# A change to a kernel

A Trainium2 kernel in Tile. Each change is traced through the code before it is run; then its result is given, and at the end why.

## The inputs

From the reference program:

~~~python
D_MODEL = 1024
BATCH = 1
SEQ = 256
DEPTH = 2
HEAD_DIM = 64
BLOCK = 128
A_GROUPS = ((128, 1), (512, 4), (2048, 16))
A_HEADS = 12
A_W = A_HEADS * HEAD_DIM
B_Q_HEADS = 16
B_KV_HEADS = 2
B_WINDOW = 128
B_QW = B_Q_HEADS * HEAD_DIM
B_KVW = B_KV_HEADS * HEAD_DIM
C_HEADS = 8
C_KEY_DIM = 64
C_VAL_DIM = 128
C_CHUNK = 128
C_QK = C_HEADS * C_KEY_DIM
C_V = C_HEADS * C_VAL_DIM
N_BRANCH = 3
D_FF = 2816
ROPE_THETA = 10000.0
LN_EPS = 1e-5
ALPHA = (2.0 * DEPTH) ** 0.25
BETA = (8.0 * DEPTH) ** -0.25
IN_SPLITS = (A_W, A_W, A_W, A_W, A_W, A_W, A_W, A_W, A_W, B_QW, B_KVW, B_KVW, C_QK, C_QK, C_V, C_V, N_BRANCH * D_MODEL)
V_COLS = (2, 5, 8, 11, 14)
IN_COLS = sum(IN_SPLITS)
kernel_name = 'hybrid_dilated_swa_retention_macaron_deepnorm'
_drawn_inputs = setup_inputs
def setup_inputs(seed: int = 0) -> dict:
    key = jax.random.key(seed)
    ks = jax.random.split(key, 20)
    f32 = jnp.float32
    def nrm(k, shape, scale):
        return jax.random.normal(k, shape, f32) * scale
    x = jax.random.normal(ks[0], (BATCH, SEQ, D_MODEL), f32)
    offsets = jax.random.randint(ks[1], (BATCH, 1), 0, 4096, dtype=jnp.int32)
    positions = (jnp.arange(SEQ, dtype=jnp.int32)[None, :] + offsets).astype(jnp.int32)
    col_scale = jnp.concatenate([jnp.full((n,), BETA if i in V_COLS else 1.0, f32) for i, n in enumerate(IN_SPLITS)])
    w_in = nrm(ks[2], (DEPTH, D_MODEL, IN_COLS), D_MODEL ** -0.5) * col_scale
    gate_bias = nrm(ks[3], (DEPTH, N_BRANCH * D_MODEL), 0.02)
    attn_sinks = nrm(ks[4], (DEPTH, B_Q_HEADS), 0.5)
    w_proj_a = nrm(ks[5], (DEPTH, A_W, D_MODEL), BETA * A_W ** -0.5)
    w_proj_b = nrm(ks[6], (DEPTH, B_QW, D_MODEL), BETA * B_QW ** -0.5)
    w_proj_c = nrm(ks[7], (DEPTH, C_V, D_MODEL), BETA * C_V ** -0.5)
    w_out = nrm(ks[8], (DEPTH, D_MODEL, D_MODEL), BETA * D_MODEL ** -0.5)
    ffn1_up = nrm(ks[9], (DEPTH, D_MODEL, 2 * D_FF), D_MODEL ** -0.5)
    ffn1_down = nrm(ks[10], (DEPTH, D_FF, D_MODEL), BETA * D_FF ** -0.5)
    ffn2_up = nrm(ks[11], (DEPTH, D_MODEL, 2 * D_FF), D_MODEL ** -0.5)
    ffn2_down = nrm(ks[12], (DEPTH, D_FF, D_MODEL), BETA * D_FF ** -0.5)
    ln1_g = 1.0 + nrm(ks[13], (DEPTH, D_MODEL), 0.02)
    ln1_b = nrm(ks[14], (DEPTH, D_MODEL), 0.02)
    ln2_g = 1.0 + nrm(ks[15], (DEPTH, D_MODEL), 0.02)
    ln2_b = nrm(ks[16], (DEPTH, D_MODEL), 0.02)
    ln3_g = 1.0 + nrm(ks[17], (DEPTH, D_MODEL), 0.02)
    ln3_b = nrm(ks[18], (DEPTH, D_MODEL), 0.02)
    return {'x': x, 'positions': positions, 'w_in': w_in, 'gate_bias': gate_bias, 'attn_sinks': attn_sinks,
            'w_proj_a': w_proj_a, 'w_proj_b': w_proj_b, 'w_proj_c': w_proj_c, 'w_out': w_out,
            'ffn1_up': ffn1_up, 'ffn1_down': ffn1_down, 'ffn2_up': ffn2_up, 'ffn2_down': ffn2_down,
            'ln1_g': ln1_g, 'ln1_b': ln1_b, 'ln2_g': ln2_g, 'ln2_b': ln2_b, 'ln3_g': ln3_g, 'ln3_b': ln3_b}
def setup_inputs(seed=0):
    import zlib
    import numpy as np
    out = dict(_drawn_inputs(seed))
    spreads = {}
    factors = {'gate_bias': 64.0, 'attn_sinks': 25.19, 'w_proj_a': 4.295, 'w_proj_b': 4.003}
    for name, (base, spread) in spreads.items():
        noise = np.random.default_rng([zlib.crc32(name.encode()), seed]).standard_normal(out[name].shape)
        drawn = base * np.exp(spread * noise) if base else spread * noise
        out[name] = __import__('jax').numpy.asarray(drawn.astype(out[name].dtype))
    for name, factor in factors.items():
        out[name] = (out[name] * factor).astype(out[name].dtype)
    return out
~~~

## The kernel

This version passes the check below. Parts that the changes do not touch are left out, as marked.

~~~python
import math
from collections import deque
from contextlib import ExitStack
import numpy as np
import concourse.bass as bass
import concourse.tile as tile
from concourse import mybir
F32 = mybir.dt.float32
F32R = mybir.dt.float32r
I32 = mybir.dt.int32
AF = mybir.ActivationFunctionType
OP = mybir.AluOpType
PS = bass.MemoryType.PSUM
S, D, DEPTH, DFF = 256, 1024, 2, 2816
NA, HB, HC = 12, 16, 8
ALPHA = float(np.float32((2.0 * DEPTH) ** 0.25))
EPS = float(np.float32(1e-5))
NEG = -1e30
AW = 768
OFF_QB = 9 * AW
OFF_KB = OFF_QB + 1024
OFF_CQ = OFF_KB + 256
OFF_CK = OFF_CQ + 512
OFF_CV = OFF_CK + 512
OFF_CG = OFF_CV + 1024
OFF_G = OFF_CG + 1024
PI_ORDER = np.concatenate([np.arange(0, S, 2), np.arange(1, S, 2)])
def up_cols(j):
    return np.concatenate([np.arange(256 * j, 256 * j + 256), DFF + np.arange(256 * j, 256 * j + 256)])
def a_cols(part, s):
    return part * AW + 256 * s + np.arange(256)
def mixer_chunks():
    out = []
    for n in range(2):
        out.append(("bq", n, OFF_QB + 512 * n + np.arange(512)))
    out.append(("bkv", 0, np.concatenate([OFF_KB + np.arange(256), a_cols(8, 0)])))
    for s in range(3):
        for g in range(3):
            out.append(("aqk", (s, g), np.concatenate([a_cols(3 * g, s), a_cols(3 * g + 1, s)])))
        out.append(("av12", s, np.concatenate([a_cols(2, s), a_cols(5, s)])))
        if s == 1:
            out.append(("av3", 1, np.concatenate([a_cols(8, 1), a_cols(8, 2)])))
    out.append(("cq", 0, OFF_CQ + np.arange(512)))
    out.append(("ck", 0, OFF_CK + np.arange(512)))
    for n in range(2):
        out.append(("cg", n, OFF_CG + 512 * n + np.arange(512)))
    for n in range(2):
        out.append(("cv", n, OFF_CV + 512 * n + np.arange(512)))
    return out
def k_groups(kt):
    r = kt % 4
    return ([(0, r)] if r else []) + [(k, 4) for k in range(r, kt, 4)]
def plan():
    out = []
    std = lambda n: 512 * n + np.arange(512)
    def ffn(w):
        for j in range(11):
            out.append((w + "_up", "up", j, up_cols(j), 8))
        for n in range(2):
            out.append((w + "_down", "down", n, std(n), 22))
    ffn("ffn1")
    for kind, arg, cols in mixer_chunks():
        out.append(("w_in", kind, arg, cols, 8))
    for b, (w, kt) in enumerate((("w_proj_a", 6), ("w_proj_b", 8), ("w_proj_c", 8))):
        for n in range(2):
            out.append(("w_in", "gate", (b, n), OFF_G + 1024 * b + std(n), 8))
        for n in range(2):
            out.append((w, "proj", (b, n), std(n), kt))
    for n in range(2):
        out.append(("w_out", "out", n, std(n), 8))
    ffn("ffn2")
    return out
def unit_order():
    p = plan()
    units, outs = [], []
    for c, (_, kind, _, _, kt) in enumerate(p):
# ... lines 77 to 84 left out
    pos = PI_ORDER
# ... lines 86 to 99 left out
def decay():
    f = np.float32
    h = np.arange(HC, dtype=f)
    lg = np.log1p(-np.exp2(f(-5.0) - h))
    i = np.arange(256, dtype=f)
    rel = i[None, :] - np.arange(128, dtype=f)[:, None]
    t = np.exp(lg[:, None, None] * np.maximum(rel, f(0.0)))
    t = np.where(rel >= 0, t, f(0.0)) * f(0.125)
    return np.ascontiguousarray(t.transpose(1, 0, 2)).astype(f)
class Kernel:
    PREP = 3
    STAGE = 3
    def __init__(self, ctx, tc, a):
        self.tc, self.nc, self.a = tc, tc.nc, a
        self.ctx = ctx
        pool = lambda n, **k: ctx.enter_context(tc.tile_pool(name=n, **k))
        self.per = pool("per", bufs=1)
        self.wst = pool("wst", bufs=self.STAGE)
        self.whl = pool("whl", bufs=4)
        self.sml = pool("sml", bufs=4)
        self.acc = pool("acc", bufs=4, space=PS)
        self.pt = pool("pt", bufs=2, space=PS)
        self.p1 = pool("p1", bufs=1, space=PS)
        self.tasks, self.fresh = [[], []], []
        self.waiting = deque()
        self.fast = False
        self.now = 0
    def start(self, gen):
        self.fresh.append(gen)
    def queue(self, gen):
        self.waiting.append((self.now + 2, gen))
    def tick(self, half):
        alive = []
        for g in self.tasks[half]:
            try:
                next(g)
                alive.append(g)
            except StopIteration:
                pass
        if self.waiting and self.waiting[0][0] <= self.now and (half == 1 or self.fast):
            g = self.waiting.popleft()[1]
            next(g)
            alive.append(g)
        self.tasks[half] = alive + self.fresh
        self.fresh = []
        self.now += 1
    def busy(self):
        return self.waiting or self.fresh or self.tasks[0] or self.tasks[1]
    def drain(self):
        while self.busy():
            self.tick(0)
            self.tick(1)
# ... lines 152 to 163 left out
        for c, k, n, _ in self.units:
# ... lines 165 to 169 left out
    def dma_until(self, u):
        while self.dma_next <= min(u, len(self.units) - 1):
            _, _, n, off = self.units[self.dma_next]
            t = self.wst.tile([128, 4, 512], F32, name="ws")
            w = self.a["w"]
            src = bass.AP(tensor=w.tensor, offset=w.offset + off, ap=[[n * 512, 128], [1, n * 512]])
            if self.dma_next:
                self.nc.sync.dma_start(t[:, :n].rearrange("p k n -> p (k n)"), src)
            else:
                for k in range(n):
                    src = bass.AP(tensor=w.tensor, offset=w.offset + off + 512 * k, ap=[[n * 512, 128], [1, 512]])
                    self.nc.sync.dma_start(t[:, k], src)
            self.staged[self.dma_next] = t
            self.dma_next += 1
    def hi_until(self, u):
        while self.hi_next <= min(u, len(self.units) - 1):
            v = self.hi_next
            n = self.units[v][2]
            self.dma_until(v)
            wh = self.whl.tile([128, 4, 512], F32R, name="wh")
            wl = self.whl.tile([128, 4, 512], F32R, name="wl")
            self.ready[v] = (wh, wl)
            if v:
                self.nc.scalar.activation(wh[:, :n], self.staged[v][:, :n], AF.Copy)
            self.hi_next += 1
    def lo_until(self, u):
        self.hi_until(u)
        while self.lo_next <= min(u, len(self.units) - 1):
            v = self.lo_next
            n = self.units[v][2]
            ws = self.staged.pop(v)
            wh, wl = self.ready[v]
            if v:
                self.nc.vector.tensor_tensor(wl[:, :n], ws[:, :n], wh[:, :n].bitcast(F32), op=OP.subtract)
            else:
                for k in range(n):
                    self.split(wh[:, k], wl[:, k], ws[:, k])
            self.lo_next += 1
            self.dma_until(v + self.STAGE)
    def mm_unit(self, u, t):
        nc = self.nc
        c, k0, n, _ = self.units[u]
        ch = self.chunks[c]
        self.fast = ch["kind"] in ("cq", "ck", "cg", "cv") or len(self.waiting) > 0 and self.waiting[0][1].__name__ == "b_item"
        if ch["ps"][t] is None:
            ch["ps"][t] = self.acc.tile([128, 512], F32, name="acc")
        ps = ch["ps"][t]
        wh, wl = self.ready[u]
        if ch["kind"] == "gate" and ch["arg"][1] == 0 and k0 == 0 and t == 0:
            self.drain()
            self.queue_yT(ch["arg"][0], 6 if ch["arg"][0] == 0 else 8)
        ch["left"][t] -= 1
        parts = self.lhs(ch, t)
        for c0, c1, f in parts:
            for k in range(n):
                h, l = f(k0 + k)
                first = k0 + k == 0 and c0 == 0
                last = ch["left"][t] == 0 and k == n - 1
                kw = dict(skip_group_check=len(parts) > 1)
                nc.tensor.matmul(ps[:, c0:c1], l, wh[:, k, c0:c1], start=first, stop=False, **kw)
                nc.tensor.matmul(ps[:, c0:c1], h, wl[:, k, c0:c1], start=False, stop=False, **kw)
                nc.tensor.matmul(ps[:, c0:c1], h, wh[:, k, c0:c1], start=False, stop=last, **kw)
        if ch["left"][t] == 0:
            getattr(self, "done_" + ch["kind"])(ch, t, ps)
            ch["ps"][t] = None
    def lhs(self, ch, t):
        kind = ch["kind"]
        def nat(hi, lo):
            return lambda k: (hi(k)[:, 128 * t:128 * t + 128], lo(k)[:, 128 * t:128 * t + 128])
        def perm(v):
            return v.rearrange("p (a c) -> p c a", c=2)[:, t]
        if kind == "down":
            f = nat(lambda k: self.hT[0][:, k, :], lambda k: self.hT[1][:, k, :])
        elif kind == "proj":
            y = self.yT[ch["arg"][0]]
            f = nat(lambda k: y[k // 4][0][:, k % 4, :], lambda k: y[k // 4][1][:, k % 4, :])
        elif kind == "out":
            y = self.mT
            f = nat(lambda k: y[k // 4][0][:, k % 4, :], lambda k: y[k // 4][1][:, k % 4, :])
        else:
            f = nat(lambda k: self.xT[0][:, k, :], lambda k: self.xT[1][:, k, :])
            p = lambda k: (perm(self.xT[0][:, k, :]), perm(self.xT[1][:, k, :]))
            if kind in ("aqk", "av12", "av3"):
                f = p
            elif kind == "bkv":
                return [(0, 256, f), (256, 512, p)]
        return [(0, 512, f)]
    def setup(self):
        nc, a = self.nc, self.a
        self.x = [self.per.tile([128, 1024], F32, name=f"x{t}") for t in range(2)]
        for t in range(2):
            nc.scalar.dma_start(self.x[t], a["x"][128 * t:128 * t + 128])
        self.dma_until(self.STAGE - 1)
        self.ident = self.per.tile([128, 128], F32, name="ident")
        nc.scalar.dma_start(self.ident, a["ident"])
        self.xT = [self.per.tile([128, 8, 256], F32R, name=f"xT{i}") for i in range(2)]
        self.mask = self.per.tile([128, 1280], F32, name="mask")
        self.g = self.per.tile([128, 1024], F32, name="gain")
        self.b = self.per.tile([128, 1024], F32, name="bias")
        self.sink = self.per.tile([128, DEPTH, HB], F32, name="sink")
        self.nhalf = self.per.tile([128, 4], F32, name="nhalf")
        nc.vector.memset(self.nhalf, -0.5)
        self.cos = self.per.tile([128, 4, 32], F32, name="cos")
        self.sin = self.per.tile([128, 4, 64], F32, name="sin")
        self.st = [self.per.tile([128, 2, 6], F32, name=f"st{t}") for t in range(2)]
    def late_setup(self):
        nc, a = self.nc, self.a
        nc.scalar.dma_start(self.mask, a["mask"])
        sk = a["attn_sinks"]
        nc.scalar.dma_start(self.sink, bass.AP(tensor=sk.tensor, offset=sk.offset, ap=[[0, 128], [HB, DEPTH], [1, HB]]))
        with ExitStack() as c:
            p = c.enter_context(self.tc.tile_pool(name="trig", bufs=1))
            pos = p.tile([128, 4], I32, name="pos")
            nc.scalar.dma_start(pos, a["pos"])
            inv = p.tile([128, 32], F32, name="inv")
            iv = a["inv"]
            nc.scalar.dma_start(inv, bass.AP(tensor=iv.tensor, offset=iv.offset, ap=[[0, 128], [1, 32]]))
            pf = p.tile([128, 4], F32, name="pf")
            nc.vector.tensor_copy(pf, pos)
            ang = p.tile([128, 4, 32], F32, name="ang")
            for j in range(4):
                nc.vector.tensor_scalar(ang[:, j], inv, pf[:, j:j + 1], None, op0=OP.mult)
            n = p.tile([128, 4, 32], F32, name="n")
            nc.vector.tensor_scalar(n, ang, float(1.0 / (2.0 * math.pi)), None, op0=OP.mult)
            nc.vector.tensor_scalar(n, n, 12582912.0, None, op0=OP.add)
            nc.vector.tensor_scalar(n, n, 12582912.0, None, op0=OP.subtract)
            rest = 2.0 * math.pi
            for bits in (7, 7, 7, 24):
                e = math.floor(math.log2(rest))
                q = 2.0 ** (e - bits + 1)
                part = round(rest / q) * q if bits == 24 else math.floor(rest / q) * q
                rest -= part
                nc.vector.scalar_tensor_tensor(ang, n, -float(part), ang, op0=OP.mult, op1=OP.add)
            lim = 3.1415925
            nc.vector.tensor_scalar(ang, ang, lim, -lim, op0=OP.min, op1=OP.max)
            nc.scalar.activation(self.sin[:, :, 32:64], ang, AF.Sin)
            neg = p.tile([128, 4, 32], F32, name="neg")
            nc.vector.tensor_scalar(neg, ang, -1.0, None, op0=OP.mult)
            nc.vector.tensor_tensor(ang, ang, neg, op=OP.max)
            nc.vector.tensor_scalar(ang, ang, -1.0, math.pi / 2.0, op0=OP.mult, op1=OP.add)
            nc.scalar.activation(self.cos, ang, AF.Sin)
            nc.vector.tensor_scalar(self.sin[:, :, 0:32], self.sin[:, :, 32:64], -1.0, None, op0=OP.mult)
    def load_gain(self, which, l):
        nc = self.nc
        for t, n in ((self.g, "g"), (self.b, "b")):
            v = self.a[f"ln{which}_{n}"]
            nc.sync.dma_start(t, bass.AP(tensor=v.tensor, offset=v.offset + l * D, ap=[[0, 128], [1, D]]))
    def split(self, hi, lo, ps):
        self.nc.scalar.activation(hi, ps, AF.Copy)
        self.nc.vector.tensor_tensor(lo, ps, hi.bitcast(F32), op=OP.subtract)
    def x_transposes(self, t):
        nc = self.nc
        for j in range(2):
            ps = self.pt.tile([128, 4, 128], F32, name="T")
            for k in range(4):
                c = 512 * j + 128 * k
                nc.tensor.transpose(ps[:, k], self.x[t][:, c:c + 128], self.ident)
            sl = lambda v: v[:, 4 * j:4 * j + 4, 128 * t:128 * t + 128]
            self.split(sl(self.xT[0]), sl(self.xT[1]), ps)
    def residual(self, t, n, ps, scale):
        nc = self.nc
        xs = self.x[t][:, 512 * n:512 * n + 512]
        nc.vector.scalar_tensor_tensor(xs, xs, scale, ps, op0=OP.mult, op1=OP.add)
        nc.vector.bn_stats(self.st[t][:, n], xs)
    def norm(self, t, eps):
        nc = self.nc
        mv = self.sml.tile([128, 2], F32, name="mv")
        nc.vector.bn_aggr(mv, self.st[t])
        rs = self.sml.tile([128, 1], F32, name="rs")
# ... lines 339 to 345 left out
    def done_up(self, ch, t, ps):
        nc, j = self.nc, ch["arg"]
        sa = self.fp.tile([128, 256], F32, name="sa", bufs=2)
        nc.scalar.activation(sa, ps[:, :256], AF.Silu)
        if t == 0:
            self.h = self.fp.tile([128, 2, 256], F32, name="h", bufs=2)
        nc.vector.tensor_tensor(self.h[:, t], sa, ps[:, 256:], op=OP.mult)
        if t == 1:
            self.start(self.h_transposes(j, self.h))
    def h_transposes(self, j, h):
        nc = self.nc
        ps = self.pt.tile([128, 2, 256], F32, name="T")
        for b in range(2):
            for t in range(2):
                nc.tensor.transpose(ps[:, b, 128 * t:128 * t + 128], h[:, t, 128 * b:128 * b + 128], self.ident)
        self.split(self.hT[0][:, 2 * j:2 * j + 2], self.hT[1][:, 2 * j:2 * j + 2], ps)
        yield
    def done_down(self, ch, t, ps):
        n = ch["arg"]
        self.residual(t, n, ps, 2.0 * ALPHA)
        if n == 1:
            self.norm(t, 4.0 * EPS)
    def rope(self, dst, ps, trig, heads):
        nc = self.nc
        cos, sin = self.cos[:, trig], self.sin[:, trig]
        w = 64 * heads
        t1 = self.mp.tile([128, 512], F32, name="rt", bufs=2)
        t2 = self.mp.tile([128, 512], F32, name="rt", bufs=2)
        v = lambda x: x.rearrange("p (h d) -> p h d", d=64)
        hv = lambda x, i: v(x)[:, :, 32 * i:32 * i + 32]
        u = lambda x: x.rearrange("p (h d) -> p h d", d=32)
        nc.vector.tensor_tensor(u(t1[:, :w]), u(ps), cos[:, None, :].to_broadcast([128, 2 * heads, 32]), op=OP.mult)
        for i in range(2):
            nc.vector.tensor_tensor(hv(t2[:, :w], i), hv(ps, 1 - i),
                                    sin[:, None, 32 * i:32 * i + 32].to_broadcast([128, heads, 32]), op=OP.mult)
        nc.vector.tensor_tensor(dst, t1[:, :w], t2[:, :w], op=OP.add)
    def qk_task(self, ro, slab, t, srcs):
        nc = self.nc
        ps = self.pt.tile([128, 4, 128], F32, name="T")
        for i, c in enumerate(srcs):
            nc.tensor.transpose(ps[:, i], c, self.ident)
        nc.scalar.activation(slab[:, :len(srcs), 128 * t:128 * t + 128], ps[:, :len(srcs)], AF.Copy)
        yield
    def roped(self, ch, t, ps, trig, slab):
        ro = self.mp.tile([128, 512], F32, name="ro", bufs=2)
        self.rope(ro, ps, trig, 8)
        self.start(self.qk_task(ro, slab, t, [ro[:, 128 * b:128 * b + 128] for b in range(4)]))
    def new_slab(self):
        return self.mp.tile([128, 4, 256], F32, name="slab", bufs=6)
    def done_aqk(self, ch, t, ps):
        s, g = ch["arg"]
        if t == 0:
            self.aqk[s, g] = self.new_slab()
        self.roped(ch, t, ps, 2 + t, self.aqk[s, g])
    def va(self, s):
        if s not in self.av:
            self.av[s] = self.mp.tile([128, 3, 2, 256], F32, name="va", bufs=2)
        return self.av[s]
    def done_av12(self, ch, t, ps):
        s = ch["arg"]
        self.nc.scalar.activation(self.va(s)[:, 0:2, t], ps.rearrange("p (g c) -> p g c", g=2), AF.Copy)
        if t == 1 and s != 1:
            self.queue_a(s)
    def done_av3(self, ch, t, ps):
        for s in (1, 2):
            self.nc.scalar.activation(self.va(s)[:, 2, t], ps[:, 256 * s - 256:256 * s], AF.Copy)
        if t == 1:
            self.queue_a(1)
    def done_bkv(self, ch, t, ps):
        nc = self.nc
        nc.scalar.activation(self.va(0)[:, 2, t], ps[:, 256:], AF.Copy)
        if t == 0:
            self.kb = self.mp.tile([128, 2, 256], F32, name="kb", bufs=1)
            self.vb = self.mp.tile([128, 2, 128], F32, name="vb", bufs=1)
        nc.scalar.activation(self.vb[:, t], ps[:, 128:256], AF.Copy)
        ro = self.mp.tile([128, 512], F32, name="ro", bufs=2)
        self.rope(ro[:, :128], ps[:, :128], t, 2)
        nc.vector.tensor_copy(ro[:, 128:384].rearrange("p (g r d) -> p g r d", g=2, r=2),
                              ro[:, :128].rearrange("p (g d) -> p g d", g=2)[:, :, None, :].to_broadcast([128, 2, 2, 64]))
        self.start(self.qk_task(ro, self.kb, t, [ro[:, 128:256], ro[:, 256:384]]))
        if t == 1:
            for n in range(2):
                for h in range(8):
                    self.queue(self.b_item(n, h))
    def queue_a(self, s):
        for h in range(4):
            for t in range(2):
                self.queue(self.a_item(s, h, t))
    def at(self):
        return self.mp.tile([128, 512], F32, name="at", bufs=4)
    def transpose_p(self, P, n):
        nc = self.nc
        ps = self.pt.tile([128, 512], F32, name="T")
        for i in range(n):
            nc.tensor.transpose(ps[:, 128 * i:128 * i + 128], P[:, 128 * i:128 * i + 128], self.ident)
        T = self.at()
        nc.scalar.activation(T[:, :128 * n], ps[:, :128 * n], AF.Copy)
        return T
    def a_item(self, s, h, t):
        nc = self.nc
        if h == 0 and t == 0:
            self.a_den[s] = self.sml.tile([128, 2, 4], F32, name="aden", bufs=2)
            if s == 0:
                self.y[0] = self.mp.tile([128, 2, 1024], F32, name="y", bufs=3)
        den = self.a_den[s]
        r = slice(64 * (h % 2), 64 * (h % 2) + 64)
        b = h // 2
        tq = slice(128 * t, 128 * t + 128)
        Sp = self.p1.tile([128, 512], F32, name="S")
        for g in range(3):
            k = self.aqk[s, g]
            dst, keys = ((slice(0, 256), slice(0, 256)), (slice(256, 384), tq), (slice(384, 512), tq))[g]
            nc.tensor.matmul(Sp[:, dst], k[r, b, tq], k[r, 2 + b, keys], start=True, stop=True)
        P = self.at()
        mx = self.sml.tile([128, 1], F32, name="mx")
        nc.vector.tensor_tensor_reduce(out=P, in0=Sp, in1=self.mask[:, 512 * t:512 * t + 512], op0=OP.add, op1=OP.max,
                                       scale=1.0, scalar=-3e38, accum_out=mx)
        nc.vector.tensor_scalar(mx, mx, -0.125, None, op0=OP.mult)
        nc.scalar.activation(P, P, AF.Exp, bias=mx, scale=0.125, accum_out=den[:, t, h:h + 1])
        yield
        T = self.transpose_p(P, 4)
        yield
        if h == 0 and t == 0:
            self.a_u[s] = self.p1.tile([128, 2, 4, 64], F32, name="U")
        U = self.a_u[s]
        v = self.av[s][:, :, :, 64 * h:64 * h + 64]
        for i, (g, kt) in enumerate(((0, 0), (0, 1), (1, t), (2, t))):
            nc.tensor.matmul(U[:, t, h], T[:, 128 * i:128 * i + 128], v[:, g, kt], start=i == 0, stop=i == 3)
        if h == 3 and t == 1:
            rd = self.sml.tile([128, 2, 4], F32, name="ard", bufs=2)
            nc.vector.reciprocal(rd, den)
            for tt in range(2):
                nc.vector.tensor_tensor(self.y[0][:, tt, 256 * s:256 * s + 256].rearrange("p (h d) -> p h d", d=64),
                                        U[:, tt], rd[:, tt, :, None].to_broadcast([128, 4, 64]), op=OP.mult)
        yield
    def done_bq(self, ch, t, ps):
        n = ch["arg"]
        if t == 0:
            self.bq[n] = self.new_slab()
        self.roped(ch, t, ps, t, self.bq[n])
    def b_item(self, n, h):
        nc, l = self.nc, self.layer
        q = h // 4
        if h == 0 and n == 0:
            self.y[1] = self.mp.tile([128, 2, 1024], F32, name="y", bufs=3)
        if h % 4 == 0:
            self.b_den[n, q] = self.sml.tile([128, 2, 4], F32, name="bden", bufs=2)
            self.b_es[n, q] = self.sml.tile([128, 2, 4], F32, name="bes", bufs=2)
        den, es = self.b_den[n, q], self.b_es[n, q]
        r = slice(64 * (h % 2), 64 * (h % 2) + 64)
        Q, K = self.bq[n][r, h // 2], self.kb[r, n]
        Sp = self.p1.tile([128, 512], F32, name="S")
        nc.tensor.matmul(Sp[:, 0:128], Q[:, 0:128], K[:, 0:128], start=True, stop=True)
        nc.tensor.matmul(Sp[:, 128:384], Q[:, 128:256], K, start=True, stop=True)
        P = self.at()
        mx = self.sml.tile([128, 2], F32, name="bmx")
        cols = (slice(0, 128), slice(128, 384))
        mask = (self.mask[:, 1152:1280], self.mask[:, 1024:1280])
        for t in range(2):
            nc.vector.tensor_tensor_reduce(out=P[:, cols[t]], in0=Sp[:, cols[t]],
                                           in1=mask[t], op0=OP.add, op1=OP.max, scale=1.0, scalar=-3e38, accum_out=mx[:, t:t + 1])
        sk = self.sink[:, l, 8 * n + h:8 * n + h + 1]
        nc.vector.tensor_scalar(mx, mx, 0.125, sk, op0=OP.mult, op1=OP.max)
        nm = self.sml.tile([128, 2], F32, name="bnm")
        nc.vector.tensor_scalar(nm, mx, -1.0, None, op0=OP.mult)
        for t in range(2):
            nc.scalar.activation(P[:, cols[t]], P[:, cols[t]], AF.Exp, bias=nm[:, t:t + 1], scale=0.125,
                                 accum_out=den[:, t, h % 4:h % 4 + 1])
        nc.scalar.activation(es[:, :, h % 4], mx, AF.Exp, bias=sk, scale=-1.0)
        yield
        T = self.transpose_p(P, 3)
        yield
        if h % 4 == 0:
            self.b_u[n, q] = self.p1.tile([128, 2, 4, 64], F32, name="U")
        U = self.b_u[n, q]
        v = self.vb[:, :, 64 * n:64 * n + 64]
        nc.tensor.matmul(U[:, 0, h % 4], T[:, 0:128], v[:, 0], start=True, stop=True)
        nc.tensor.matmul(U[:, 1, h % 4], T[:, 128:256], v[:, 0], start=True, stop=False)
        nc.tensor.matmul(U[:, 1, h % 4], T[:, 256:384], v[:, 1], start=False, stop=True)
        if h % 4 == 3:
            nc.vector.tensor_tensor(den, den, es, op=OP.add)
            rd = self.sml.tile([128, 2, 4], F32, name="brd", bufs=2)
            nc.vector.reciprocal(rd, den)
            for t in range(2):
                c0 = 512 * n + 256 * q
                nc.vector.tensor_tensor(self.y[1][:, t, c0:c0 + 256].rearrange("p (h d) -> p h d", d=64),
                                        U[:, t], rd[:, t, :, None].to_broadcast([128, 4, 64]), op=OP.mult)
        yield
    def done_cq(self, ch, t, ps):
        if t == 0:
            self.cqk = [self.new_slab(), None]
        self.roped(ch, t, ps, t, self.cqk[0])
    def done_ck(self, ch, t, ps):
        if t == 0:
            self.cqk[1] = self.new_slab()
        self.roped(ch, t, ps, t, self.cqk[1])
        if t == 1:
            self.dec = []
            for i in range(2):
                d = self.new_slab()
                self.nc.gpsimd.dma_start(d, self.a["decay"][:, 4 * i:4 * i + 4])
                self.dec.append(d)
    def done_cg(self, ch, t, ps):
        n = ch["arg"]
        if n == 0 and t == 0:
            self.y[2] = self.mp.tile([128, 2, 1024], F32, name="y", bufs=3)
        self.nc.scalar.activation(self.y[2][:, t, 512 * n:512 * n + 512], ps, AF.Silu)
    def done_cv(self, ch, t, ps):
        n = ch["arg"]
        if t == 0:
            self.cv[n] = self.mp.tile([128, 2, 512], F32, name="va", bufs=2)
        self.nc.scalar.activation(self.cv[n][:, t], ps, AF.Copy)
        if t == 1:
            for h in range(4):
                self.queue(self.c_item(4 * n + h))
    def c_item(self, h):
        nc = self.nc
        r = slice(64 * (h % 2), 64 * (h % 2) + 64)
        Q, K = self.cqk[0][r, h // 2], self.cqk[1][r, h // 2]
        Sp = self.p1.tile([128, 512], F32, name="S")
        nc.tensor.matmul(Sp[:, 0:256], K[:, 0:128], Q, start=True, stop=True)
        nc.tensor.matmul(Sp[:, 256:384], K[:, 128:256], Q[:, 128:256], start=True, stop=True)
        A = self.at()
        dec = self.dec[h // 4][:, h % 4]
        nc.vector.tensor_tensor(A[:, 0:256], Sp[:, 0:256], dec, op=OP.mult)
        nc.vector.tensor_tensor(A[:, 256:384], Sp[:, 256:384], dec[:, 0:128], op=OP.mult)
        yield
        if h % 2 == 0:
            self.c_u = self.p1.tile([128, 2, 2, 128], F32, name="U")
        U = self.c_u
        v = self.cv[h // 4][:, :, 128 * (h % 4):128 * (h % 4) + 128]
        nc.tensor.matmul(U[:, 0, h % 2], A[:, 0:128], v[:, 0], start=True, stop=True)
        nc.tensor.matmul(U[:, 1, h % 2], A[:, 128:256], v[:, 0], start=True, stop=False)
        nc.tensor.matmul(U[:, 1, h % 2], A[:, 256:384], v[:, 1], start=False, stop=True)
        if h % 2 == 1:
            st = self.sml.tile([128, 4, 6], F32, name="cst", bufs=2)
            mv = self.sml.tile([128, 4, 2], F32, name="cmv", bufs=2)
            for i in range(4):
                nc.vector.bn_stats(st[:, i], U[:, i // 2, i % 2])
                nc.vector.bn_aggr(mv[:, i], st[:, i:i + 1])
            rs = self.sml.tile([128, 4], F32, name="crs", bufs=2)
            nc.vector.tensor_scalar(rs, mv[:, :, 1], EPS, None, op0=OP.add)
            nc.gpsimd.tensor_tensor(rs, rs, self.nhalf, op=OP.pow)
            z = self.y[2].rearrange("p t (h d) -> p t h d", d=128)[:, :, h - 1:h + 1]
            for i in range(4):
                nc.vector.scalar_tensor_tensor(z[:, i // 2, i % 2], U[:, i // 2, i % 2], mv[:, i, 0:1],
                                               z[:, i // 2, i % 2], op0=OP.subtract, op1=OP.mult)
            for t in range(2):
                nc.vector.tensor_tensor(z[:, t], z[:, t], rs[:, 2 * t:2 * t + 2, None].to_broadcast([128, 2, 128]),
                                        op=OP.mult)
        yield
    def queue_yT(self, br, nb):
        self.yT[br] = []
        for j in range(0, nb, 4):
            self.yT[br].append(tuple(self.mp.tile([128, 4, 256], F32R, name="slab", bufs=6) for _ in range(2)))
        for half in range(2):
            self.tasks[half].append(self.yT_task(br, range(2 * half, nb, 4)))
    def yT_task(self, br, blocks):
        nc = self.nc
        for b in blocks:
            ps = self.pt.tile([128, 2, 256], F32, name="T")
            for i in range(2):
                for t in range(2):
                    if br == 0:
                        dst = ps[:, i].rearrange("p (a c) -> p c a", c=2)[:, t]
                    else:
                        dst = ps[:, i, 128 * t:128 * t + 128]
                    nc.tensor.transpose(dst, self.y[br][:, t, 128 * (b + i):128 * (b + i) + 128], self.ident)
            hi, lo = self.yT[br][b // 4]
            self.split(hi[:, b % 4:b % 4 + 2], lo[:, b % 4:b % 4 + 2], ps)
            yield
    def done_gate(self, ch, t, ps):
        nc, (br, n), l = self.nc, ch["arg"], ch["layer"]
        if t == 0:
            gb = self.a["gate_bias"]
            self.gb = self.mp.tile([128, 512], F32, name="rt", bufs=2)
            nc.sync.dma_start(self.gb, bass.AP(tensor=gb.tensor, offset=gb.offset + l * 3 * D + br * D + 512 * n,
                                               ap=[[0, 128], [1, 512]]))
        g = self.at()
        self.gate[n, t] = g
        nc.vector.tensor_tensor(g, ps, self.gb, op=OP.add)
        nc.scalar.activation(g, g, AF.Sigmoid)
    def done_proj(self, ch, t, ps):
        nc, (br, n) = self.nc, ch["arg"]
        sl = slice(512 * n, 512 * n + 512)
        if br == 0 and n == 0 and t == 0:
            self.m = self.mp.tile([128, 2, 1024], F32, name="y", bufs=3)
        g = self.gate[n, t]
        m = self.m[:, t, sl]
        if br == 0:
            nc.vector.tensor_tensor(m, ps, g, op=OP.mult)
        else:
            nc.vector.tensor_tensor(g, ps, g, op=OP.mult)
            nc.vector.tensor_tensor(m, m, g, op=OP.add)
        if br == 2:
            if t == 0:
                self.mT.append(tuple(self.mp.tile([128, 4, 256], F32R, name="slab", bufs=6) for _ in range(2)))
            if t == 1:
                self.start(self.mT_task(n))
    def mT_task(self, n):
        nc = self.nc
        for b in range(0, 4, 2):
            ps = self.pt.tile([128, 2, 256], F32, name="T")
            for i in range(2):
                for t in range(2):
                    c = 512 * n + 128 * (b + i)
                    nc.tensor.transpose(ps[:, i, 128 * t:128 * t + 128], self.m[:, t, c:c + 128], self.ident)
            hi, lo = self.mT[n]
            self.split(hi[:, b:b + 2], lo[:, b:b + 2], ps)
        yield
    def done_out(self, ch, t, ps):
        n = ch["arg"]
        self.residual(t, n, ps, ALPHA)
        if n == 1:
            self.norm(t, EPS)
    def open_phase(self, kind, l):
        es = ExitStack()
        if kind == "ffn":
            self.fp = es.enter_context(self.tc.tile_pool(name="ffn", bufs=1, reuse_waits="tile"))
            self.hT = [self.fp.tile([128, 22, 256], F32R, name=f"hT{i}") for i in range(2)]
        else:
            self.mp = es.enter_context(self.tc.tile_pool(name="mix", bufs=1, reuse_waits="tile"))
# ... lines 668 to 672 left out
    def run(self):
        self.build_units()
        self.setup()
        W = 3
        which = {"ffn1": 1, "mix": 2, "ffn2": 3}
        phases = []
        for u, (c, _, _, _) in enumerate(self.units):
# ... lines 680 to 683 left out
        for i, ((l, name), s, e) in enumerate(phases):
# ... lines 685 to 690 left out
            for u in (s, s + 1):
                self.mm_unit(u, 0)
            if i == 0:
                self.late_setup()
            self.hi_until(s + W)
            if i:
                self.x_transposes(1)
            self.mm_unit(s + 2, 0)
            self.lo_until(s + W)
            self.load_gain(which[name], l)
            for j in range(W):
                self.mm_unit(s + j, 1)
                self.tick(1)
# ... lines 704 to 729 left out
    def phase_name(self, c):
        g = self.chunks[c]["gemm"]
        return g[:4] if g.startswith("ffn") else "mix"
def build(tc, a):
    with ExitStack() as ctx:
        k = Kernel(ctx, tc, a)
        ctx.enter_context(tc.manual_schedule())
        k.run()
# ... lines 738 to 748 left out
    pos = get("positions").astype(np.int32).reshape(S)
# ... lines 750 to 761 left out
def INV_FREQ():
    return np.power(np.float32(10000.0), -np.arange(32, dtype=np.float32) / np.float32(32)).astype(np.float32)
def kernel(**inputs):
# ... lines 765 to 768 left out
    for name, v in host_arrays(inputs).items():
        arrays[f"in_{name}_dram"] = v
        aps[name] = nc.dram_tensor(f"in_{name}_dram", v.shape, mybir.dt.from_np(v.dtype), kind="ExternalInput").ap()
    aps["out"] = nc.dram_tensor("out_0_dram", (1, S, D), F32, kind="ExternalOutput").ap()
# ... lines 773 to 777 left out
~~~

## The check

Each version is built for the chip and then run in the instruction-level simulator with its race detector on. The run must end, and the outputs must be finite and agree with the reference within bounds. A version can fail by a data race, a semaphore race, a deadlock, NaN or inf, wrong values, a read of memory that it has not written, or a refusal by the build. The simulator fills memory that was never written with NaN and refuses most reads of bytes that still belong to an earlier tile. Tile gives a tile its slot at its first write; tiles of one tag take their slots in the order in which the code first writes them, while other ready work may be reordered; a deadlock over slots is found when the kernel is built. The race detector takes semaphore waits and drains, with what follows from them, as order. Queue order serves between TensorE's matmuls and transposes, except in the row-tile case below; on another engine it does not order a compute instruction's write after an earlier compute instruction's read, whatever the distance. It also counts as data races, when nothing orders them, two engines on one PSUM bank and 32-partition quadrant, reads included; two matmuls from different row tiles of one tiling mode into one bank and quadrant; and two Pool instructions in which different Q7 cores both read or both write the same 16 partitions, the cores being counted from each operand's start partition. A wait on an engine's compute instruction covers its earlier compute instructions. Most reads of SBUF or PSUM bytes last written under another tensor's name are refused, padding included.

## Change 1, to the kernel above

~~~diff
--- before.py
+++ after.py
@@ -34,18 +34,17 @@
     for n in range(2):
         out.append(("bq", n, OFF_QB + 512 * n + np.arange(512)))
     out.append(("bkv", 0, np.concatenate([OFF_KB + np.arange(256), a_cols(8, 0)])))
+    out.append(("cq", 0, OFF_CQ + np.arange(512)))
+    out.append(("ck", 0, OFF_CK + np.arange(512)))
+    for n in range(2):
+        out.append(("cg", n, OFF_CG + 512 * n + np.arange(512)))
+        out.append(("cv", n, OFF_CV + 512 * n + np.arange(512)))
     for s in range(3):
         for g in range(3):
             out.append(("aqk", (s, g), np.concatenate([a_cols(3 * g, s), a_cols(3 * g + 1, s)])))
         out.append(("av12", s, np.concatenate([a_cols(2, s), a_cols(5, s)])))
         if s == 1:
             out.append(("av3", 1, np.concatenate([a_cols(8, 1), a_cols(8, 2)])))
-    out.append(("cq", 0, OFF_CQ + np.arange(512)))
-    out.append(("ck", 0, OFF_CK + np.arange(512)))
-    for n in range(2):
-        out.append(("cg", n, OFF_CG + 512 * n + np.arange(512)))
-    for n in range(2):
-        out.append(("cv", n, OFF_CV + 512 * n + np.arange(512)))
     return out
 def k_groups(kt):
     r = kt % 4
@@ -61,7 +60,7 @@
     ffn("ffn1")
     for kind, arg, cols in mixer_chunks():
         out.append(("w_in", kind, arg, cols, 8))
-    for b, (w, kt) in enumerate((("w_proj_a", 6), ("w_proj_b", 8), ("w_proj_c", 8))):
+    for b, w, kt in ((1, "w_proj_b", 8), (2, "w_proj_c", 8), (0, "w_proj_a", 6)):
         for n in range(2):
             out.append(("w_in", "gate", (b, n), OFF_G + 1024 * b + std(n), 8))
         for n in range(2):
@@ -109,6 +108,7 @@
 class Kernel:
     PREP = 3
     STAGE = 3
+    SLABS = 8
     def __init__(self, ctx, tc, a):
         self.tc, self.nc, self.a = tc, tc.nc, a
         self.ctx = ctx
@@ -210,13 +210,14 @@
         nc = self.nc
         c, k0, n, _ = self.units[u]
         ch = self.chunks[c]
-        self.fast = ch["kind"] in ("cq", "ck", "cg", "cv") or len(self.waiting) > 0 and self.waiting[0][1].__name__ == "b_item"
+        self.fast = len(self.waiting) > 4
         if ch["ps"][t] is None:
             ch["ps"][t] = self.acc.tile([128, 512], F32, name="acc")
         ps = ch["ps"][t]
         wh, wl = self.ready[u]
         if ch["kind"] == "gate" and ch["arg"][1] == 0 and k0 == 0 and t == 0:
-            self.drain()
+            if ch["arg"][0] == 0:
+                self.drain()
             self.queue_yT(ch["arg"][0], 6 if ch["arg"][0] == 0 else 8)
         ch["left"][t] -= 1
         parts = self.lhs(ch, t)
@@ -257,15 +258,15 @@
     def setup(self):
         nc, a = self.nc, self.a
         self.x = [self.per.tile([128, 1024], F32, name=f"x{t}") for t in range(2)]
-        for t in range(2):
-            nc.scalar.dma_start(self.x[t], a["x"][128 * t:128 * t + 128])
-        self.dma_until(self.STAGE - 1)
         self.ident = self.per.tile([128, 128], F32, name="ident")
         nc.scalar.dma_start(self.ident, a["ident"])
+        nc.sync.dma_start(self.x[0][:, :512], a["x"][:128, :512])
+        nc.scalar.dma_start(self.x[0][:, 512:], a["x"][:128, 512:])
+        self.dma_until(1)
+        nc.scalar.dma_start(self.x[1], a["x"][128:])
+        self.dma_until(self.STAGE - 1)
         self.xT = [self.per.tile([128, 8, 256], F32R, name=f"xT{i}") for i in range(2)]
         self.mask = self.per.tile([128, 1280], F32, name="mask")
-        self.g = self.per.tile([128, 1024], F32, name="gain")
-        self.b = self.per.tile([128, 1024], F32, name="bias")
         self.sink = self.per.tile([128, DEPTH, HB], F32, name="sink")
         self.nhalf = self.per.tile([128, 4], F32, name="nhalf")
         nc.vector.memset(self.nhalf, -0.5)
@@ -273,47 +274,50 @@
         self.sin = self.per.tile([128, 4, 64], F32, name="sin")
         self.st = [self.per.tile([128, 2, 6], F32, name=f"st{t}") for t in range(2)]
     def late_setup(self):
-        nc, a = self.nc, self.a
-        nc.scalar.dma_start(self.mask, a["mask"])
-        sk = a["attn_sinks"]
-        nc.scalar.dma_start(self.sink, bass.AP(tensor=sk.tensor, offset=sk.offset, ap=[[0, 128], [HB, DEPTH], [1, HB]]))
-        with ExitStack() as c:
-            p = c.enter_context(self.tc.tile_pool(name="trig", bufs=1))
-            pos = p.tile([128, 4], I32, name="pos")
-            nc.scalar.dma_start(pos, a["pos"])
-            inv = p.tile([128, 32], F32, name="inv")
-            iv = a["inv"]
-            nc.scalar.dma_start(inv, bass.AP(tensor=iv.tensor, offset=iv.offset, ap=[[0, 128], [1, 32]]))
-            pf = p.tile([128, 4], F32, name="pf")
-            nc.vector.tensor_copy(pf, pos)
-            ang = p.tile([128, 4, 32], F32, name="ang")
-            for j in range(4):
-                nc.vector.tensor_scalar(ang[:, j], inv, pf[:, j:j + 1], None, op0=OP.mult)
-            n = p.tile([128, 4, 32], F32, name="n")
-            nc.vector.tensor_scalar(n, ang, float(1.0 / (2.0 * math.pi)), None, op0=OP.mult)
-            nc.vector.tensor_scalar(n, n, 12582912.0, None, op0=OP.add)
-            nc.vector.tensor_scalar(n, n, 12582912.0, None, op0=OP.subtract)
-            rest = 2.0 * math.pi
-            for bits in (7, 7, 7, 24):
-                e = math.floor(math.log2(rest))
-                q = 2.0 ** (e - bits + 1)
-                part = round(rest / q) * q if bits == 24 else math.floor(rest / q) * q
-                rest -= part
-                nc.vector.scalar_tensor_tensor(ang, n, -float(part), ang, op0=OP.mult, op1=OP.add)
-            lim = 3.1415925
-            nc.vector.tensor_scalar(ang, ang, lim, -lim, op0=OP.min, op1=OP.max)
-            nc.scalar.activation(self.sin[:, :, 32:64], ang, AF.Sin)
-            neg = p.tile([128, 4, 32], F32, name="neg")
-            nc.vector.tensor_scalar(neg, ang, -1.0, None, op0=OP.mult)
-            nc.vector.tensor_tensor(ang, ang, neg, op=OP.max)
-            nc.vector.tensor_scalar(ang, ang, -1.0, math.pi / 2.0, op0=OP.mult, op1=OP.add)
-            nc.scalar.activation(self.cos, ang, AF.Sin)
-            nc.vector.tensor_scalar(self.sin[:, :, 0:32], self.sin[:, :, 32:64], -1.0, None, op0=OP.mult)
-    def load_gain(self, which, l):
-        nc = self.nc
+        nc, a, p = self.nc, self.a, self.fp
+        sk, iv = a["attn_sinks"], a["inv"]
+        pos = p.tile([128, 4], I32, name="pos")
+        inv = p.tile([128, 32], F32, name="inv")
+        q = nc.gpsimd
+        q.dma_start(pos, a["pos"])
+        q.dma_start(inv, bass.AP(tensor=iv.tensor, offset=iv.offset, ap=[[0, 128], [1, 32]]))
+        q.dma_start(self.sink, bass.AP(tensor=sk.tensor, offset=sk.offset, ap=[[0, 128], [HB, DEPTH], [1, HB]]))
+        q.dma_start(self.mask, a["mask"])
+        for _ in range(6):
+            yield
+        pf = p.tile([128, 4], F32, name="pf")
+        ang = p.tile([128, 4, 32], F32, name="ang")
+        n = p.tile([128, 4, 32], F32, name="n")
+        nc.vector.tensor_copy(pf, pos)
+        for j in range(4):
+            nc.vector.tensor_scalar(ang[:, j], inv, pf[:, j:j + 1], None, op0=OP.mult)
+        yield
+        nc.vector.tensor_scalar(n, ang, float(1.0 / (2.0 * math.pi)), None, op0=OP.mult)
+        nc.vector.tensor_scalar(n, n, 12582912.0, None, op0=OP.add)
+        nc.vector.tensor_scalar(n, n, 12582912.0, None, op0=OP.subtract)
+        yield
+        rest = 2.0 * math.pi
+        for bits in (7, 7, 7, 24):
+            u = 2.0 ** (math.floor(math.log2(rest)) - bits + 1)
+            part = round(rest / u) * u if bits == 24 else math.floor(rest / u) * u
+            rest -= part
+            nc.vector.scalar_tensor_tensor(ang, n, -float(part), ang, op0=OP.mult, op1=OP.add)
+        yield
+        lim = 3.1415925
+        nc.vector.tensor_scalar(ang, ang, lim, -lim, op0=OP.min, op1=OP.max)
+        nc.scalar.activation(self.sin[:, :, 32:64], ang, AF.Sin)
+        nc.vector.tensor_scalar(n, ang, -1.0, None, op0=OP.mult)
+        nc.vector.tensor_tensor(ang, ang, n, op=OP.max)
+        yield
+        nc.vector.tensor_scalar(ang, ang, -1.0, math.pi / 2.0, op0=OP.mult, op1=OP.add)
+        nc.scalar.activation(self.cos, ang, AF.Sin)
+        nc.vector.tensor_scalar(self.sin[:, :, 0:32], self.sin[:, :, 32:64], -1.0, None, op0=OP.mult)
+        yield
+    def load_gain(self, which, l, tiles):
+        self.g, self.b = tiles
         for t, n in ((self.g, "g"), (self.b, "b")):
             v = self.a[f"ln{which}_{n}"]
-            nc.sync.dma_start(t, bass.AP(tensor=v.tensor, offset=v.offset + l * D, ap=[[0, 128], [1, D]]))
+            self.nc.gpsimd.dma_start(t, bass.AP(tensor=v.tensor, offset=v.offset + l * D, ap=[[0, 128], [1, D]]))
     def split(self, hi, lo, ps):
         self.nc.scalar.activation(hi, ps, AF.Copy)
         self.nc.vector.tensor_tensor(lo, ps, hi.bitcast(F32), op=OP.subtract)
@@ -391,7 +395,9 @@
         self.rope(ro, ps, trig, 8)
         self.start(self.qk_task(ro, slab, t, [ro[:, 128 * b:128 * b + 128] for b in range(4)]))
     def new_slab(self):
-        return self.mp.tile([128, 4, 256], F32, name="slab", bufs=6)
+        return self.mp.tile([128, 4, 256], F32, name="slab", bufs=self.SLABS)
+    def new_y(self):
+        return self.mp.tile([128, 2, 1024], F32, name="y", bufs=3)
     def done_aqk(self, ch, t, ps):
         s, g = ch["arg"]
         if t == 0:
@@ -413,10 +419,11 @@
             self.queue_a(1)
     def done_bkv(self, ch, t, ps):
         nc = self.nc
-        nc.scalar.activation(self.va(0)[:, 2, t], ps[:, 256:], AF.Copy)
         if t == 0:
+            self.y[0] = self.new_y()
             self.kb = self.mp.tile([128, 2, 256], F32, name="kb", bufs=1)
             self.vb = self.mp.tile([128, 2, 128], F32, name="vb", bufs=1)
+        nc.scalar.activation(self.y[0][:, t, 768:], ps[:, 256:], AF.Copy)
         nc.scalar.activation(self.vb[:, t], ps[:, 128:256], AF.Copy)
         ro = self.mp.tile([128, 512], F32, name="ro", bufs=2)
         self.rope(ro[:, :128], ps[:, :128], t, 2)
@@ -445,8 +452,6 @@
         nc = self.nc
         if h == 0 and t == 0:
             self.a_den[s] = self.sml.tile([128, 2, 4], F32, name="aden", bufs=2)
-            if s == 0:
-                self.y[0] = self.mp.tile([128, 2, 1024], F32, name="y", bufs=3)
         den = self.a_den[s]
         r = slice(64 * (h % 2), 64 * (h % 2) + 64)
         b = h // 2
@@ -468,9 +473,12 @@
         if h == 0 and t == 0:
             self.a_u[s] = self.p1.tile([128, 2, 4, 64], F32, name="U")
         U = self.a_u[s]
-        v = self.av[s][:, :, :, 64 * h:64 * h + 64]
         for i, (g, kt) in enumerate(((0, 0), (0, 1), (1, t), (2, t))):
-            nc.tensor.matmul(U[:, t, h], T[:, 128 * i:128 * i + 128], v[:, g, kt], start=i == 0, stop=i == 3)
+            if s == 0 and g == 2:
+                v = self.y[0][:, kt, 768 + 64 * h:832 + 64 * h]
+            else:
+                v = self.av[s][:, g, kt, 64 * h:64 * h + 64]
+            nc.tensor.matmul(U[:, t, h], T[:, 128 * i:128 * i + 128], v, start=i == 0, stop=i == 3)
         if h == 3 and t == 1:
             rd = self.sml.tile([128, 2, 4], F32, name="ard", bufs=2)
             nc.vector.reciprocal(rd, den)
@@ -482,12 +490,12 @@
         n = ch["arg"]
         if t == 0:
             self.bq[n] = self.new_slab()
+            if n == 0:
+                self.y[1] = self.new_y()
         self.roped(ch, t, ps, t, self.bq[n])
     def b_item(self, n, h):
         nc, l = self.nc, self.layer
         q = h // 4
-        if h == 0 and n == 0:
-            self.y[1] = self.mp.tile([128, 2, 1024], F32, name="y", bufs=3)
         if h % 4 == 0:
             self.b_den[n, q] = self.sml.tile([128, 2, 4], F32, name="bden", bufs=2)
             self.b_es[n, q] = self.sml.tile([128, 2, 4], F32, name="bes", bufs=2)
@@ -548,7 +556,7 @@
     def done_cg(self, ch, t, ps):
         n = ch["arg"]
         if n == 0 and t == 0:
-            self.y[2] = self.mp.tile([128, 2, 1024], F32, name="y", bufs=3)
+            self.y[2] = self.new_y()
         self.nc.scalar.activation(self.y[2][:, t, 512 * n:512 * n + 512], ps, AF.Silu)
     def done_cv(self, ch, t, ps):
         n = ch["arg"]
@@ -594,15 +602,17 @@
                 nc.vector.tensor_tensor(z[:, t], z[:, t], rs[:, 2 * t:2 * t + 2, None].to_broadcast([128, 2, 128]),
                                         op=OP.mult)
         yield
+    def pair(self):
+        return tuple(self.mp.tile([128, 4, 256], F32R, name="slab", bufs=self.SLABS) for _ in range(2))
     def queue_yT(self, br, nb):
-        self.yT[br] = []
-        for j in range(0, nb, 4):
-            self.yT[br].append(tuple(self.mp.tile([128, 4, 256], F32R, name="slab", bufs=6) for _ in range(2)))
+        self.yT[br] = {}
         for half in range(2):
             self.tasks[half].append(self.yT_task(br, range(2 * half, nb, 4)))
     def yT_task(self, br, blocks):
         nc = self.nc
         for b in blocks:
+            if b // 4 not in self.yT[br]:
+                self.yT[br][b // 4] = self.pair()
             ps = self.pt.tile([128, 2, 256], F32, name="T")
             for i in range(2):
                 for t in range(2):
@@ -628,20 +638,23 @@
     def done_proj(self, ch, t, ps):
         nc, (br, n) = self.nc, ch["arg"]
         sl = slice(512 * n, 512 * n + 512)
-        if br == 0 and n == 0 and t == 0:
-            self.m = self.mp.tile([128, 2, 1024], F32, name="y", bufs=3)
+        if br == 1 and n == 0 and t == 0:
+            self.m = self.new_y()
         g = self.gate[n, t]
         m = self.m[:, t, sl]
-        if br == 0:
+        if br == 1:
             nc.vector.tensor_tensor(m, ps, g, op=OP.mult)
         else:
             nc.vector.tensor_tensor(g, ps, g, op=OP.mult)
             nc.vector.tensor_tensor(m, m, g, op=OP.add)
-        if br == 2:
+        if br == 0:
             if t == 0:
-                self.mT.append(tuple(self.mp.tile([128, 4, 256], F32R, name="slab", bufs=6) for _ in range(2)))
+                self.mT.append(self.pair())
             if t == 1:
                 self.start(self.mT_task(n))
+                if n == 1:
+                    self.load_gain(2, ch["layer"], [self.mp.tile([128, 1024], F32, name="slab", bufs=self.SLABS)
+                                                    for _ in range(2)])
     def mT_task(self, n):
         nc = self.nc
         for b in range(0, 4, 2):
@@ -691,13 +704,14 @@
             for u in (s, s + 1):
                 self.mm_unit(u, 0)
             if i == 0:
-                self.late_setup()
+                self.start(self.late_setup())
             self.hi_until(s + W)
             if i:
                 self.x_transposes(1)
             self.mm_unit(s + 2, 0)
             self.lo_until(s + W)
-            self.load_gain(which[name], l)
+            if name != "mix":
+                self.load_gain(which[name], l, [self.fp.tile([128, 1024], F32, name=f"gain{j}") for j in range(2)])
             for j in range(W):
                 self.mm_unit(s + j, 1)
                 self.tick(1)
~~~

### Trace

1. Hunks in order.
   - `mixer_chunks`: cq, ck, cg0, cv0, cg1, cv1 now run between bkv and the aqk chunks. The last mixer chunk is now av12 with s=2.
   - `plan`: the branches run in the order 1, 2, 0.
   - `SLABS = 8`: tag "slab" goes from 6 to 8 slots of 4 KiB.
   - `mm_unit`: `self.fast` is a length test, and the drain happens only before branch 0.
   - `setup`: x DMAs are split, and gain and bias leave pool "per".
   - `late_setup`: a generator with tiles in `self.fp` and DMAs on gpsimd.
   - `load_gain`: tiles are passed in.
   - bkv/`a_item`: the V of s=0, g=2 lives in `y[0][:, t, 768:]`.
   - `new_y` and `pair`: y tiles are created at other places; yT slabs are made lazily.
   - `done_proj`: m starts at branch 1 and mT at branch 0, with a gain load into tag "slab".
   - `run`: `start(late_setup())`; gains from fp in the ffn phases.

2. Space. "per" loses 2 x 4096 B and tag "slab" gains 2 x 4096 B, so in the mixer phase the net change is 0 B. In the ffn phase the pool is far smaller than mix (hT is 44 KiB, plus sa, h, 8 KiB of gains and under 2 KiB of trig). This closes.

3. Setup and trig. x[0] is written as columns :512 by sync and 512: by scalar, and x[1] by `a["x"][128:]`, 128 rows: all bytes are covered. In `late_setup`, `n` is overwritten by `-ang` after its last use in the reductions, and max(ang, -ang) follows, the same arithmetic as before. It needs 6 + 5 yields, and ffn1 has more than 30 units, so it ends inside the phase. cos, sin and mask are first read in the mixer.

4. V in y[0]. `done_bkv` writes columns 768:1024 for t=0 and 1. `a_item` writes 256s:256s+256, at most 768, and reads `768 + 64 * h:832 + 64 * h`, up to 1024. The yT blocks of branch 0 stop at column 768. No overlap; `va(0)[:, 2]` is no longer read because of `if s == 0 and g == 2`.

5. Tag "y", 3 slots: y[0] at bkv, then y[1] and y[2], then m as the fourth at `done_proj` with br=1, n=0. Is y[1] free by then? Its last readers are the `yT_task(1)` transposes, queued at gate(1,0): two trips per half, emitted before proj(1,0) ends. Free.

6. Does the PSUM tag "U" (one slot) survive the new b-to-c neighbourhood? A c item writes U in its second stage and a b item in its third. If b15 pops at a tick(0) and c0 at the next tick(1), U would be asked for too early. Taking two units per chunk (`k_groups(8)` gives two groups of 4) and two ticks per unit: 16 b items are queued at now=N and the first pops at N+2. Lengths after cq, ck, cg0: 13, 9, 5. cv0: 4, 3, none (length 3 is not fast), then four c items are queued and a pop leaves 6. cg1: tick(0) pops b14 and leaves 5, tick(1) pops b15 and leaves 4, not fast. c0 pops at the following tick(1). Its second stage then runs in the tick of b15's third stage, after it in the task list. Order holds.

7. Tag "va", 2 slots: cv0, cv1, va(0), va(1), va(2). The c items are all popped before av12(0). The a items of s=0 are popped during the aqk chunks of s=1, before av3 writes va(2). This closes under the same tick count.

8. Tag "slab", 8 slots: bq0, bq1, cq, ck, dec0, dec1, aqk(0,0), aqk(0,1) fill them. aqk(0,2) takes bq0's, and later ones follow released tiles. At gate(1,0) three slots hold aqk(2,*), leaving room for four yT slabs. Later, gains take what yT(2) left and mT(1) what yT(0) left. No shortage.

9. The conditional drain. Before, every branch's first gate called `self.drain()`, so no attention item was in flight when gates took tiles. Now `if ch["arg"][0] == 0` skips it for branch 1. What is still queued? av12(2) at t=1 calls `queue_a(2)`: 8 a items, queued at now=N, immediately before gate(1,0). Which tag do both use? `at` returns tag "at" with `bufs=4`. `a_item` takes P and T from it, and `done_gate` takes `g = self.at()`, kept in `self.gate[n, t]` until `done_proj`.

10. Run by hand, live "at" tiles:
   - gate(1,0) unit 1: tick(0) nothing due; tick(1) pops a0: {a0P}.
   - Unit 2: `done_gate` t=0 takes g00; tick(0) pops a1 (length 7 > 4, fast): {a0P, g00, a1P}. `done_gate` t=1 takes g01: four live.
   - tick(1): a0's transposes free a0P and a0T takes that slot: {g00, a1P, g01, a0T}. Then a2 is popped and its P is written by `tensor_tensor_reduce`: a fifth tile.

   a0T is freed only by a0's third stage and a1P by a1's second, both emitted later.

11. Might a2P simply be delayed until those later PE instructions run? Lenient reading: yes, perhaps. Follow on. gate(1,1) takes g10 and g11, so all four slots go to gates, none freed before `done_proj`. At that point a3 to a7 still need P or T. The P of a5 is a VectorE write emitted before proj(1,0) finishes. The release of g00 needs `tensor_tensor(m, ps, g)` on VectorE, later in the same in-order queue, which `tc.manual_schedule()` keeps in the written order. So a5P waits on an instruction behind it. That is a cycle even with the lenient reading.

12. Could the items finish in time? Eight items at no more than one pop per tick, with the first due two ticks on, against four gate units of eight ticks in all, and the fast pace ending at length 4. They cannot. Without gates, the fast pace already keeps four live (two P and two T), so no slack exists. The hidden tick loop and `unit_order` could alter exact positions, but the printed prefix shows one `tick(1)` per t=1 unit.

13. Remaining places. mT and gains in branch 0 follow the retained drain. Gate tiles of branch 2 meet no items, as the a items would be done. `self.m` is written first by br=1, matching the plan order.

14. Weighing. The arithmetic and layouts check out; U is close but ordered. The slot shortage in "at" comes with a fixed emission order and is met on every schedule. It should appear as a slot deadlock at build time. The forecast is D; the residual doubt is the left-out unit order and run loop.

Verdict before the run: it deadlocks (chance of passing: 12 in 100).

### Result

The version deadlocked.

~~~text
DeadlockException: Deadlock detected!
Tile ws_4391 (needed by I-4392, InstDMACopy from kernel.py::177) is waiting for a slot of tag 'ws' (without tag= or offset=, a tile's tag is its name) of pool 'wst' (bufs=3); all of that tag's slots are held by ws_4174, ws_4253, ws_4322.
Tile at_4379 (needed by I-4380, InstActivation from kernel.py::449) is waiting for a slot of tag 'at' (without tag= or offset=, a tile's tag is its name) of pool 'mix' (bufs=4); all of that tag's slots are held by at_4190, at_4226, at_4338, at_4367.
If the tiles on a line above must be live at the same time, raise bufs= for their tag or give some of them another tag.
  line 787, in kernel: with tile.TileContext(nc) as tc:
~~~

## Trying a fix

Steps 9 and 11 find this fault. The four holders of 'at', at_4190, at_4226, at_4338 and at_4367, are likely the gates of branch 1. The waiting at_4379, written by InstActivation I-4380 at line 449, is an item's T. The wait of ws_4391 follows from it.

~~~diff
--- before.py
+++ after.py
@@ -632,5 +632,12 @@
             nc.sync.dma_start(self.gb, bass.AP(tensor=gb.tensor, offset=gb.offset + l * 3 * D + br * D + 512 * n,
                                                ap=[[0, 128], [1, 512]]))
-        g = self.at()
+        if br == 1 and n == 0:
+            g = self.mp.tile([128, 512], F32, name="ro", bufs=2)
+        elif br == 1:
+            if t == 0:
+                self.gate_pair = self.mp.tile([128, 2, 512], F32, name="va", bufs=2)
+            g = self.gate_pair[:, t]
+        else:
+            g = self.at()
         self.gate[n, t] = g
         nc.vector.tensor_tensor(g, ps, self.gb, op=OP.add)
~~~

Branch 1 gates leave "at" to the eight items, whose peak is four. Two use the "ro" slots, idle after the last rope; two share the "va" slot of s=1, while s=2 keeps the other. Both tags keep their sizes, so no bytes are added. By the printed ticks the last item ends with proj(1,1), before branch 2 takes "at". The left-out run loop and numerical faults hidden by the deadlock remain the risk. Chance of passing: 80 in 100.

The patched version passed the check.

The run confirms that the build and the whole check pass once branch 1's gates leave `at`; it was not run on a chip. The patch cures the fault and keeps the overlap of attention items with branch 1. It adds no drain, but ties those gates to the slots of `ro` and `va`. Its tick count, "the last item ends with proj(1,1)", and its idle `va` slot lean on left-out lines, and neither was tested alone. Branch 2's gates still share `at`, protected only by that count.

## Why change 1 failed

The deciding rule is slot capacity plus queue order: a gate tile keeps its slot until `done_proj`, and tiles of one tag are first written in code order. The next item's `P` therefore waits behind the blocked `T` copy. That `P` is written by VectorE, whose instructions `tc.manual_schedule()` keeps in the written order, and the `tensor_tensor` in `done_proj` that would release a gate stands behind it. Before the change, the unconditional `self.drain()` finished every item before a gate took a tile.

On a chip. The build stops while the instructions are being ordered, so no program exists and nothing reaches a chip.

The trace in hindsight. The forecast was right. Step 9 found the removed drain and step 11 decided it with "all four slots go to gates".

Step 11's blocked write is not the reported one: "The P of a5 is a VectorE write" leads to "a5P waits on an instruction behind it". The reported waiter is an activation, the T copy in `transpose_p`, which comes first in the tag's order. The VectorE cycle of step 11 still stands behind it. Step 10's "a fifth tile", a2P, was likewise not the tile named. Step 11's "a3 to a7 still need P or T" counts one item too many: continued with the ticks of step 10, a3's T is first written between g10 and g11, so after g11 the first tile still needed is a4's T.

Steps 6, 10 and 12 rest on the left-out `unit_order` and `run`. The first run settled the doubt about slots in `at`. The patched version, which keeps the order of b and c items of step 6, passed the check.

To carry over. When a change makes a drain conditional, list the tile tags shared by the work still queued and the work that follows, and count long-held tiles against `bufs`. Then, under `tc.manual_schedule()`, follow the blocked write's in-order engine queue to see whether the release depends on something behind it.
